# A change to a kernel

A Trainium2 kernel in raw Bass. Each change is traced through the code before it is run; then its result is given, and at the end why.

## The inputs

From the reference program:

~~~python
D_MODEL = 1024
BATCH = 1
SEQ = 1024
DEPTH = 1
CHUNK = 64
PLE_DIM = 256
EPS = 1e-6
LRU_WIDTH = D_MODEL // 2
LRU_BLOCKS = 8
LRU_BLOCK = LRU_WIDTH // LRU_BLOCKS
CONV_WIDTH = 4
LRU_C = 8.0
N_Q_HEADS = 8
N_KV_HEADS = 2
HEAD_DIM = 64
Q_GROUP = N_Q_HEADS // N_KV_HEADS
WINDOW = 128
WINDOW_CHUNKS = WINDOW // CHUNK
ATTN_WIDTH = N_Q_HEADS * HEAD_DIM
KV_WIDTH = N_KV_HEADS * HEAD_DIM
MIX_WIDTH = LRU_WIDTH + ATTN_WIDTH
IN_WIDTH = 2 * LRU_WIDTH + ATTN_WIDTH + 2 * KV_WIDTH
D_FF = 4 * D_MODEL
NEG_INF = -1e30
kernel_name = "hymba_rglru_swa_sink_alibi_block"
_drawn_inputs = setup_inputs
def setup_inputs(seed: int = 0) -> dict:
    key = jax.random.key(seed)
    ks = jax.random.split(key, 24)
    f32 = jnp.float32
    def nrm(k, shape, scale):
        return jax.random.normal(k, shape, f32) * scale
    def gain(k, shape):
        return 1.0 + 0.05 * jax.random.normal(k, shape, f32)
    a0 = jax.random.uniform(ks[10], (DEPTH, LRU_WIDTH), f32, 0.9, 0.999)
    base = a0 ** (1.0 / LRU_C)
    lam = jnp.log(base) - jnp.log1p(-base)
    return {
        "x": nrm(ks[0], (BATCH, SEQ, D_MODEL), 1.0),
        "p": nrm(ks[1], (DEPTH, BATCH, SEQ, PLE_DIM), 1.0),
        "g_mix": gain(ks[2], (DEPTH, D_MODEL)),
        "w_in": nrm(ks[3], (DEPTH, D_MODEL, IN_WIDTH), D_MODEL ** -0.5),
        "w_conv": nrm(ks[4], (DEPTH, CONV_WIDTH, LRU_WIDTH), CONV_WIDTH ** -0.5),
        "b_conv": nrm(ks[5], (DEPTH, LRU_WIDTH), 0.02),
        "w_lru_a": nrm(ks[6], (DEPTH, LRU_BLOCKS, LRU_BLOCK, LRU_BLOCK), LRU_BLOCK ** -0.5),
        "b_lru_a": nrm(ks[7], (DEPTH, LRU_WIDTH), 0.02),
        "w_lru_i": nrm(ks[8], (DEPTH, LRU_BLOCKS, LRU_BLOCK, LRU_BLOCK), LRU_BLOCK ** -0.5),
        "b_lru_i": nrm(ks[9], (DEPTH, LRU_WIDTH), 0.02),
        "lru_lambda": lam,
        "sinks": nrm(ks[11], (DEPTH, N_Q_HEADS), 0.5),
        "g_lru_out": gain(ks[12], (DEPTH, LRU_WIDTH)),
        "g_attn_out": gain(ks[13], (DEPTH, ATTN_WIDTH)),
        "w_out": nrm(ks[14], (DEPTH, MIX_WIDTH, D_MODEL), MIX_WIDTH ** -0.5),
        "g_ffn": gain(ks[15], (DEPTH, D_MODEL)),
        "w_ff1": nrm(ks[16], (DEPTH, D_MODEL, D_FF), D_MODEL ** -0.5),
        "w_ff2": nrm(ks[17], (DEPTH, D_FF, D_MODEL), D_FF ** -0.5),
        "g_ple": gain(ks[18], (DEPTH, D_MODEL)),
        "w_ple_gate": nrm(ks[19], (DEPTH, D_MODEL, D_MODEL), D_MODEL ** -0.5),
        "w_ple_proj": nrm(ks[20], (DEPTH, PLE_DIM, D_MODEL), PLE_DIM ** -0.5),
        "g_final": gain(ks[21], (D_MODEL,)),
    }
def setup_inputs(seed=0):
    import zlib
    import numpy as np
    out = dict(_drawn_inputs(seed))
    spreads = {}
    factors = {'b_lru_a': 21.369, 'b_lru_i': 8.0, 'g_ple': 25.929}
    for name, (base, spread) in spreads.items():
        noise = np.random.default_rng([zlib.crc32(name.encode()), seed]).standard_normal(out[name].shape)
        drawn = base * np.exp(spread * noise) if base else spread * noise
        out[name] = __import__('jax').numpy.asarray(drawn.astype(out[name].dtype))
    for name, factor in factors.items():
        out[name] = (out[name] * factor).astype(out[name].dtype)
    return out
~~~

## The kernel

This version passes the check below. Parts that the changes do not touch are left out, as marked.

~~~python
from contextlib import ExitStack
import numpy as np
import concourse.bass as bass
from concourse import mybir
F32 = mybir.dt.float32
F32R = mybir.dt.float32r
ALU = mybir.AluOpType
ACT = mybir.ActivationFunctionType
AX = mybir.AxisListType
P = 128
SEQ = 1024
D = 1024
KD = D // P
HALF = SEQ // 2
LRU = D // 2
LT = LRU // P
ATT = D // 2
HD = 64
NQ, NKV = 8, 2
CHUNK = 64
# ... lines 21 to 26 left out
UNITS = SEQ // (2 * CHUNK)
PAD = CHUNK
# ... lines 29 to 31 left out
IN_PIECES = IN_W // 256
# ... lines 33 to 38 left out
IN_GROUPS = 4 * IN_PIECES
L_GROUPS = 16
A_GROUPS = 16
L0 = IN_GROUPS
A0 = L0 + L_GROUPS
# ... lines 44 to 55 stand in the diff
                  ("lru_lambda", LT), ("g_lru_out", LT), ("g_attn_out", LT), ("g_ffn", KD), ("g_ple", KD),
                  ("g_final", KD), ("sinks", 8)):
    VEC[_name] = slice(sum(v.stop - v.start for v in VEC.values()), sum(v.stop - v.start for v in VEC.values()) + _n)
NVEC = sum(v.stop - v.start for v in VEC.values())
def build(nc, x, p, vectors, gates_w, w_in, w_out, w_ff1, w_ff2, w_ple_gate, w_ple_proj, alibi, out):
    ctx = ExitStack()
    with ctx:
        KB = 1024
        base = -(-(nc.sbuf_base) // 32) * 32
        def at(name, offset, shape, dt=F32):
            return nc.alloc_sbuf_tensor_at(name, shape, dt, offset=base + offset)
        def sem(name):
            return ctx.enter_context(nc.semaphore(name))
        XT, HH, HL, WH, WL, ST = 0, 32 * KB, 64 * KB, 96 * KB, 112 * KB, 128 * KB
        T, Y, G, Q = 144 * KB, 160 * KB, 176 * KB, 192 * KB
        KV = 208 * KB
        xT = at("xT", XT, [P, KD, SEQ])
# ... lines 73 to 78 left out
        sq = at("sq", T, [P, RING, HALF])
        acc = at("acc", T + 4 * KB, [P, SEQ])
# ... lines 81 to 86 left out
        r_lru = at("r_lru", G + 4 * KB, [P, SEQ])
# ... lines 88 to 102 left out
        pT_lo = at("pT_lo", T + 8 * KB, [P, 2, SEQ], F32R)
        pw_hi = at("pw_hi", Q, [P, PIECE], F32R)
        pw_lo = at("pw_lo", Q + 8 * KB, [P, PIECE], F32R)
        gt = at("gt", G, [P, 2, HALF])
# ... lines 107 to 113 stand in the diff
                            ("nsink", [P, 8]), ("eps", [P, 1]),
                            ("lam", [P, 6, LT]), ("nmax", [P, 2, 8]), ("smax", [P, 2, 8]),
# ... lines 116 to 118 left out
        r_mix, ident, ones, vec = (small[n] for n in ("r_mix", "ident", "ones", "vec"))
        nsink, eps, lam = (small[n] for n in ("nsink", "eps", "lam"))
        nmax, smax, esink, den = (small[n] for n in ("nmax", "smax", "esink", "den"))
        (v_mix, v_conv, v_bconv, v_ba, v_bi, v_lam, v_lru, v_att, v_ffn, v_ple, v_fin, sink) = (
            vec[:, VEC[n]] for n in VEC)
        c_tanh, c_exp = lam[:, 4, :], lam[:, 5, :]
        bank = [ctx.enter_context(nc.psum_tensor(f"bank{i}", [P, HALF], F32)) for i in range(8)]
# ... lines 126 to 132 stand in the diff
            sem(n) for n in ("main_done", "gates_done", "ss_done", "vt_done", "s_done", "pt_done", "o_done",
                             "ff1_done", "ff2_done", "gate_done", "ple_done"))
# ... lines 135 to 151 stand in the diff
            return H_FFN + 8 * (k // 4) + 4 * hf + k % 4
        def q_tile(j, hf):
            return qT[:, hf * 8:(hf + 1) * 8, j, :]
# ... lines 155 to 158 left out
        def main_bank(g):
# ... lines 160 to 162 left out
            if g - L0 < OUT_BANKS:
                return bank[i], max(q for q in range(L0) if q % IN_BANKS == i)
            return bank[i], g - OUT_BANKS
        def piece_free(eng, n):
            if n < IN_PIECES:
# ... lines 168 to 173 stand in the diff
            def load_x(i):
                hf, k = i // 4, 2 * (i % 4)
                sp.dma_start(xT[:, k:k + 2, half(hf)], x.rearrange("(k p) t -> p k t", p=P)[:, k:k + 2, half(hf)]
                             ).then_inc(x_in[i], 16)
            def load_half(s, src):
                if s >= STAGES:
                    sp.wait_ge(w_split, s - STAGES + 1)
                sp.dma_start(stage[:, s % STAGES, :], src).then_inc(stage_in[s % STAGES], 16)
# ... lines 182 to 184 left out
            sp.dma_start(vec[:, :], vectors).then_inc(vec_in, 16)
# ... lines 186 to 192 left out
            for n in range(1, IN_PIECES):
                load_piece(n, w_in, n)
                if n == 1:
                    sp.dma_start(gate_w[:, :, :, :], gates_w).then_inc(gatew_in, 16)
            load_piece(IN_PIECES, w_out, 0)
            sp.wait_ge(y_done, LT)
            sp.dma_start(bias[:, :], alibi).then_inc(bias_in, 16)
            for i in range(1, OUT_PIECES):
                load_piece(IN_PIECES + i, w_out, i)
            with sp.Fori(0, FF_BLOCKS) as b:
                for i in range(4):
                    s0 = 2 * FF_FIRST + i
                    sp.wait_ge(w_split, 4 * b + (s0 - STAGES + 1))
                    sp.dma_start(stage[:, s0 % STAGES, :], (w_ff1 if i < 2 else w_ff2)[b, i % 2]
                                 ).then_inc(stage_in[s0 % STAGES], 16)
            for i in range(9):
                if i == 1:
# ... lines 210 to 221 stand in the diff
            pool.memset(ones[:, :], 1.0).then_inc(consts, 1)
            pool.memset(eps[:, :], EPS).then_inc(consts, 1)
# ... lines 224 to 226 left out
            def low(s, dst=None):
                n = s // 2
                pool.wait_ge(w_high, s + 1)
# ... lines 230 to 260 stand in the diff
                low(2 * n + 1)
                if n == 5:
                    sums(SS_LRU, sq, acc)
                    sums(SS_LRU + 1, sq, acc)
# ... lines 265 to 273 stand in the diff
                    low(2 * 9 + 1)
                if p_ + 2 < UNITS:
                    probs(p_ + 2)
            sums(SS_ATT, sq, acc)
# ... lines 278 to 293 left out
            for s in (s0, s0 + 1):
                o = (s % 2) * HP
                low(s, (pw_lo[:, o:o + HP], pw_hi[:, o:o + HP]))
            low(s0 + 2)
            low(s0 + 3)
# ... lines 299 to 310 stand in the diff
                pe.matmul(o, whi, hh, start=first, stop=False)
                pe.matmul(o, whi, hl, start=False, stop=False)
                return pe.matmul(o, wlo, hh, start=False, stop=last)
            def group(g, n, kt, m, hf, k_h, h_first, ready):
# ... lines 315 to 317 left out
                if before is not None:
                    pe.wait_ge(main_free, before + 1)
# ... lines 320 to 331 left out
            def first_groups(hf):
                g = 2 * hf
                for k in range(KD):
# ... lines 335 to 337 left out
                    for m in range(2):
                        c = k * 256 + m * P
                        last = passes(bank[g + m][:, :], w_hi[:, 0, c:c + P], w_lo[:, 0, c:c + P],
# ... lines 341 to 346 stand in the diff
                    pe.wait_ge(rms_done, n)
                pe.matmul(bank[b][:, :], ones[:, :], total[:, half(n % 2)], start=True, stop=True
                          ).then_inc(ss_done, 1)
            def gates(j):
                pe.wait_ge(gatew_in, 16)
                pe.wait_ge(conv_done, j + 1)
                for hf in range(2):
                    for i in range(2):
# ... lines 355 to 357 left out
                        else:
                            pe.wait_ge(rms_done, SS_MIX + 2)
                        pe.matmul(bank[b][:, :], gate_w[:, i, j, :], lru_x[:, half(hf)], start=True, stop=True
                                  ).then_inc(gates_done, 1)
            def turn_v(i):
                pe.wait_ge(main_free, 4 * 4 + 4)
                pe.wait_ge(pads_ready, 2)
                if i >= 2:
                    pe.wait_ge(vt_read, i - 1)
# ... lines 367 to 387 left out
            def turn_p(u):
                pe.wait_ge(p_ready, u + 1)
                for g in range(NKV):
                    if u >= 1:
                        pe.wait_ge(pt0_read if g == 0 else pt1_read, u)
                    else:
                        pe.wait_ge(vt_read, 4)
# ... lines 395 to 398 left out
            def values(u):
                pe.wait_ge(pt0_read, u + 1)
                pe.wait_ge(pt1_read, u + 1)
                if u >= 1:
                    pe.wait_ge(o_read, u)
                else:
                    pe.wait_ge(main_free, L0)
# ... lines 406 to 410 left out
                                         start=True, stop=True)
                last.then_inc(o_done, 1)
# ... lines 413 to 428 stand in the diff
                    scores(0)
            scores(1)
            for u in range(UNITS):
                for i in range(2):
                    g = 2 * u + i
                    n, hf, m = g // 8, (g % 8) // 4, g % 4
                    group(L0 + g, IN_PIECES + n, LT, m, hf, 0, H_LRU + 4 * hf if n == 0 and m == 0 else None,
                          g % 8 == 0)
                    if i == 0:
# ... lines 438 to 453 stand in the diff
            def ff1(b, hf, m):
                j = 2 * hf + m
                if j == 0:
                    pe.wait_ge(w_split, 4 * b + 2 * (FF_FIRST + 1))
                pe.wait_ge(relu_done, 4 * b + (j + 1))
# ... lines 459 to 464 left out
            def ff2(b):
                pe.wait_ge(w_split, 4 * b + 2 * (FF_FIRST + 2))
                for hf in range(2):
                    pe.wait_ge(u_ready, 4 * b + (2 * hf + 2 + RING_FREE))
                    for m in range(KD):
                        q = KD * hf + m
                        o = bank[4 + q % 4][:, :]
                        pe.wait_ge(y_added, 16 * b + (q + 1))
                        for k in range(2):
                            c = k * D + m * P
                            hh, hl = u_hi[:, k, half(hf)], u_lo[:, k, half(hf)]
                            last = passes(o, w_hi[:, n2, c:c + P], w_lo[:, n2, c:c + P], hh, hl, k == 0, k == 1)
                        last.then_inc(ff2_done, 1)
# ... lines 478 to 484 stand in the diff
                    if hf == 0:
                        pe.wait_ge(main_free, MAIN_GROUPS - 1 + m)
# ... lines 487 to 489 left out
            pe.wait_ge(rms_done, SS_FFN + 2)
# ... lines 491 to 496 left out
            pe.wait_ge(relu_done, 4 + 4 * FF_BLOCKS)
            def gate(hf, i, m):
                n = GATE_FIRST + (0 if hf == 0 and i == 0 else 1 + i + 4 * hf)
                q = KD * hf + 2 * i + m
                if q >= 2:
                    pe.wait_ge(gate_scaled, q - 1)
# ... lines 503 to 512 left out
            def project(hf, m):
# ... lines 514 to 516 left out
                if m == 0:
                    pe.wait_ge(pp_ready, 2 * hf + 2)
                if q >= 2:
                    pe.wait_ge(x_gated, 2 * (q - 2) + 1)
# ... lines 521 to 526 left out
            for hf in range(2):
                for i in range(GATE_PIECES):
                    for m in range(2):
                        gate(hf, i, m)
                        if hf == 0 and i == 0 and m == 0:
                            pe.wait_ge(y_added, 4 + 16 * FF_BLOCKS)
                            sum_rows(SS_PLE, acc2, 4)
                    for m in range(2):
                        project(hf, 2 * i + m)
                    if hf == 0 and i == 1:
# ... lines 537 to 543 stand in the diff
                n = s // 2
                act.wait_ge(stage_in[s % STAGES], stage_count(s))
                o = (s % 2) * HP
                hi = w_hi[:, slot(n), o:o + HP] if dst is None else dst
                act.activation(hi, stage[:, s % STAGES, :], ACT.Copy).then_inc(w_high, 1)
            def stage_count(s):
                return 16 * (s // STAGES + 1)
            def split_high(i, src, scale, k, hf):
                dst = h_hi[:, k, half(hf)]
                if H_ATT <= i < H_FFN:
                    dst = by_chunk(dst)
                if scale is None:
                    act.activation(dst, src, ACT.Copy).then_inc(h_high, 1)
                else:
                    act.activation(dst, src, ACT.Copy, scale=scale).then_inc(h_high, 1)
            def square(q, ring, src):
                if q >= RING:
                    act.wait_ge(sq_used, q - RING + 1)
                dst = ring[:, q % RING, :]
                if SQ_BY[SS_LRU + 1] <= q < SQ_BY[SS_ATT + 1]:
                    dst = by_chunk(dst)
                act.activation(dst, src, ACT.Square).then_inc(sq_done, 1)
            def root(n, b, dst, width):
                act.wait_ge(ss_done, n + 1)
# ... lines 568 to 573 stand in the diff
                    if k % 2 == 0:
                        act.wait_ge(x_in[4 * hf + k // 2], 16)
                    split_high(H_MIX + KD * hf + k, xT[:, k, half(hf)], v_mix[:, k:k + 1], k, hf)
# ... lines 577 to 591 stand in the diff
                    for i, (dst, bv) in enumerate(((lru_r, v_ba), (lru_i, v_bi))):
# ... lines 593 to 598 stand in the diff
                act.activation(lru_r[:, :], lru_r[:, :], ACT.Exp, scale=c_exp[:, j:j + 1]).then_inc(lru_exp, 1)
            for g in range(IN_GROUPS):
# ... lines 601 to 606 left out
                if g in GATE_AT:
                    lru_gates(GATE_AT.index(g))
                if g - 1 in GATE_AT:
# ... lines 610 to 626 stand in the diff
                    act.wait_ge(state_done, LT)
                    act.activation(v_win[:, 4 * i:4 * i + 4, :], bank[6 + i % 2][:, :].rearrange(
                        "p (c d) -> p c d", d=P), ACT.Copy).then_inc(vt_read, 1)
            def exps(u):
                act.wait_ge(max_done, u + 1)
                for i in range(8):
                    e = prob[:, u % 2, i * P:(i + 1) * P]
                    act.activation(e, e, ACT.Exp, bias=nmax[:, u % 2, i:i + 1],
                                   accum_out=den[:, u % 2, i:i + 1]).then_inc(exp_done, 1)
                act.activation(esink[:, u % 2, :], smax[:, u % 2, :], ACT.Exp).then_inc(exp_done, 1)
            def lru_high(hf):
                act.wait_ge(main_done, IN_GROUPS - 2 + 2 * hf)
                for j in range(LT):
                    act.wait_ge(y_normed, 4 * hf + j + 1)
                    split_high(H_LRU + 4 * hf + j, yl[:, j, half(hf)], None, j, hf)
# ... lines 642 to 651 stand in the diff
                    act.wait_ge(o_done, u)
                act.activation(probT[:, 0:512], bank[6][:, :], ACT.Copy).then_inc(pt0_read, 1)
                if u == 4:
                    piece_free(act, 7)
                    high(2 * 9)
# ... lines 657 to 677 stand in the diff
                if k == 0:
# ... lines 679 to 682 left out
            def ffn_square(k, hf):
                act.wait_ge(main_free, A0 + 8 * (k // 4) + 4 * hf + k % 4 + 1)
# ... lines 685 to 726 left out
            def ple_high(hf):
                for k in range(KD):
                    act.wait_ge(y_added, 4 + 16 * (FF_BLOCKS - 1) + KD * hf + k + 1)
# ... lines 730 to 744 left out
            def sigmoid(q):
                act.wait_ge(gate_scaled, q + 1)
                act.activation(gt[:, q % 2, :], gt[:, q % 2, :], ACT.Sigmoid).then_inc(gate_sig, 1)
            def final_square(q):
# ... lines 749 to 758 stand in the diff
                if q == 4:
# ... lines 760 to 767 stand in the diff
            chained = [0]
# ... lines 769 to 772 left out
            def split_low(i, src, scale, k, hf):
                dve.wait_ge(h_high, i + 1)
                o, hi = h_lo[:, k, half(hf)], h_hi[:, k, half(hf)]
                if H_ATT <= i < H_FFN:
                    o, hi = by_chunk(o), by_chunk(hi)
                if scale is None:
                    dve.tensor_tensor(o, src, hi, ALU.subtract).then_inc(h_ready, 1)
                else:
                    dve.scalar_tensor_tensor(out=o, in0=src, scalar=scale, in1=hi, op0=ALU.mult,
                                             op1=ALU.subtract).then_inc(h_ready, 1)
            def invert(n, dst):
                dve.wait_ge(rms_done, n + 1)
                link(dve.reciprocal(dst[:, half(n % 2)], dst[:, half(n % 2)]))
            def evac(g):
                n, hf, m = g // 4, (g % 4) // 2, g % 2
                dve.wait_ge(main_done, g + 1)
                if n < 2:
                    dst = yl[:, 2 * n + m, half(hf)]
                elif n < 4:
                    dst = gl[:, 2 * (n - 2) + m, half(hf)]
                elif n == 4:
                    dst = (kT, vT)[m][:, PAD + hf * HALF:PAD + (hf + 1) * HALF]
                else:
                    dst = q_tile(2 * (n - 5) + m, hf)
                src, r = main_bank(g)[0][:, :], r_mix[:, half(hf)]
                if n >= 5:
                    src, r = by_chunk(src), by_chunk(r)
                dve.tensor_tensor(dst, src, r, ALU.mult).then_inc(main_free, 1)
            def decay():
# ... lines 802 to 811 left out
                link(dve.tensor_scalar(e, v_lam, -1.0, 0.0, ALU.mult, ALU.max))
                link(dve.scalar_tensor_tensor(out=s, in0=s, scalar=2.0, in1=e, op0=ALU.mult, op1=ALU.add))
                dve.tensor_scalar(c_tanh, s, 4.0, None, ALU.mult).then_inc(dve_chain, 1)
                chained[0] += 1
                dve.wait_ge(dve_chain, chained[0])
                dve.tensor_scalar(c_exp, s, -8.0, None, ALU.mult).then_inc(lam_ready, 1)
            def conv(j):
                if j >= 1:
                    dve.wait_ge(state_done, j)
                link(dve.tensor_scalar(lru_x[:, :], yl[:, j, :], v_conv[:, 12 + j:13 + j], v_bconv[:, j:j + 1],
                                       ALU.mult, ALU.add))
                for s in (1, 2, 3):
                    c = 4 * (3 - s) + j
                    ins = dve.scalar_tensor_tensor(out=lru_x[:, s:], in0=yl[:, j, 0:SEQ - s],
                                                   scalar=v_conv[:, c:c + 1], in1=lru_x[:, s:],
                                                   op0=ALU.mult, op1=ALU.add)
                    if s < 3:
                        link(ins)
                    else:
                        ins.then_inc(conv_done, 1)
# ... lines 832 to 841 left out
            def states(j):
                dve.wait_ge(lru_root, j + 1)
                link(dve.tensor_tensor(lru_x[:, :], lru_x[:, :], lru_u[:, :], ALU.mult))
                dve.tensor_tensor_scan(yl[:, j, :], lru_r[:, :], lru_x[:, :], 0.0, ALU.mult, ALU.add
                                       ).then_inc(state_done, 1)
            dve.memset(kT[:, 0:PAD], 0.0).then_inc(pads_ready, 1)
            dve.memset(vT[:, 0:PAD], 0.0).then_inc(pads_ready, 1)
# ... lines 849 to 865 stand in the diff
                dve.wait_ge(state_done, j + 1)
                dve.tensor_tensor(yl[:, j, :], yl[:, j, :], gl[:, j, :], ALU.mult).then_inc(y_done, 1)
            def norm_y(hf):
                invert(SS_LRU + hf, r_lru)
                for j in range(LT):
                    dve.wait_ge(sq_done, SQ_BY[SS_LRU + hf] - 3 + j)
                    dve.scalar_tensor_tensor(out=yl[:, j, half(hf)], in0=yl[:, j, half(hf)],
                                             scalar=v_lru[:, j:j + 1], in1=r_lru[:, half(hf)],
                                             op0=ALU.mult, op1=ALU.mult).then_inc(y_normed, 1)
            def low_y(hf):
                for j in range(LT):
                    dve.wait_ge(y_normed, 4 * hf + j + 1)
                    split_low(H_LRU + 4 * hf + j, yl[:, j, half(hf)], None, j, hf)
            def softmax_front(u):
                if u >= 2:
                    dve.wait_ge(pt_done, 2 * (u - 1))
                s = prob[:, u % 2, :]
                for g in range(NKV):
                    dve.wait_ge(s_done, 2 * u + g + 1)
                    dve.scalar_tensor_tensor(
                        out=s[:, g * 512:(g + 1) * 512].rearrange("p (c k) -> p c k", c=2),
                        in0=bank[4 + g][:, :].rearrange("p (c k) -> p c k", c=2), scalar=HD ** -0.5,
                        in1=bias[:, g * 256:(g + 1) * 256].unsqueeze(1).to_broadcast([P, 2, 256]),
                        op0=ALU.mult, op1=ALU.add).then_inc(s_read, 1)
                dve.wait_ge(s_read, 2 * u + 2)
                blocks = s.rearrange("p (b k) -> p b k", k=P)
                if u == 0:
                    for g in range(NKV):
                        link(dve.memset(s[:, g * 512:g * 512 + 256].rearrange("p (a k) -> p a k", a=2)[:, :, 0:PAD],
                                        NEG_INF))
                nm, sm = nmax[:, u % 2, :], smax[:, u % 2, :]
                link(dve.tensor_reduce(nm, blocks, AX.X, ALU.max))
                link(dve.scalar_tensor_tensor(out=nm, in0=nm, scalar=-1.0, in1=nsink[:, :], op0=ALU.mult,
                                              op1=ALU.min))
                dve.tensor_tensor(sm, sink, nm, ALU.add).then_inc(max_done, 1)
            def softmax_sum(u):
                dve.wait_ge(exp_done, 9 * (u + 1))
                d = den[:, u % 2, :]
                link(dve.tensor_tensor(d, d, esink[:, u % 2, :], ALU.add))
                dve.reciprocal(d, d).then_inc(den_done, 1)
            def read_o(u):
                dve.wait_ge(o_done, u + 1)
                dve.tensor_copy(qT[:, 2 * u:2 * u + 2, :, :],
                                bank[3][:, :].rearrange("p (c j q) -> p c j q", c=2, q=CHUNK)).then_inc(o_read, 1)
            def add_l(g):
                n, hf, m = g // 8, (g % 8) // 4, g % 4
# ... lines 912 to 943 stand in the diff
                if u + 1 < UNITS:
# ... lines 945 to 949 left out
                dve.tensor_copy(probT[:, 512:1024], bank[7][:, :]).then_inc(pt1_read, 1)
# ... lines 951 to 959 stand in the diff
            def add_a(g):
                n, hf, m = g // 8, (g % 8) // 4, g % 4
                dve.wait_ge(main_done, A0 + g + 1)
                s = scaled[:, g % 2, :]
# ... lines 964 to 970 stand in the diff
                add_a(g)
            invert(SS_ATT + 1, r_mix)
# ... lines 973 to 983 left out
            dve.sem_inc(u_sq, RING_FREE)
            dve.sem_inc(u_ready, RING_FREE)
            dve.sem_inc(u_high, RING_FREE)
            def hidden(b, j):
                hf, m = j // 2, j % 2
                dve.wait_ge(ff1_done, 4 * b + (j + 1))
                dve.wait_ge(u_high, 4 * b + (j - 1 + RING_FREE))
# ... lines 991 to 1001 left out
            def add_ff(b, q):
                hf, m = q // KD, q % KD
                dve.wait_ge(ff2_done, 16 * b + (q + 1))
                dst = xT[:, m, half(hf)]
# ... lines 1006 to 1033 left out
            def gate_scale(q):
                hf, m = q // KD, q % KD
                dve.wait_ge(gate_done, q + 1)
                if q >= 2:
                    dve.wait_ge(x_gated, 2 * (q - 1))
                dve.tensor_tensor(gt[:, q % 2, :], bank[q % 2][:, :], r_mix[:, half(hf)], ALU.mult
                                  ).then_inc(gate_scaled, 1)
            def gate_add(q):
                hf, m = q // KD, q % KD
                dve.wait_ge(gate_sig, q + 1)
                dve.wait_ge(ple_done, q + 1)
                dve.tensor_tensor(gt[:, q % 2, :], bank[2 + q % 2][:, :], gt[:, q % 2, :], ALU.mult
                                  ).then_inc(x_gated, 1)
# ... lines 1047 to 1058 stand in the diff
                    for k in range(4, KD):
                        split_low(H_PLE + KD + k, xT[:, k, half(1)], v_ple[:, k:k + 1], k, 1)
# ... lines 1061 to 1065 left out
                if q == KD + 4:
                    invert(SS_FIN, r_fin)
# ... lines 1068 to 1076 stand in the diff
    f = {n: np.asarray(a) for n, a in inputs.items()}
    def pieces(w, kt):
# ... lines 1079 to 1121 left out
~~~

## The check

Each version is built for the chip and then run in the instruction-level simulator with its race detector on. The run must end, and the outputs must be finite and agree with the reference within bounds. A version can fail by a data race, a semaphore race, a deadlock, NaN or inf, wrong values, a read of memory that it has not written, or a refusal by the build. The simulator fills memory that was never written with NaN and refuses most reads of bytes that still belong to an earlier tile.

## Change 1, to the kernel above

~~~diff
--- before.py
+++ after.py
@@ -44,12 +44,14 @@
 MAIN_GROUPS = A0 + A_GROUPS
 IN_BANKS = 4
 OUT_BANKS = 3
-GATE_AT = [4, 7, 10, 13]
+GATE_AT = [5, 9, 13, 17]
 H_MIX, H_LRU, H_ATT, H_FFN, H_PLE = 0, 16, 24, 32, 48
 SS_MIX, SS_LRU, SS_ATT, SS_FFN, SS_PLE, SS_FIN = 0, 2, 4, 6, 8, 10
 SQ_TILES = [8, 8, 4, 4, 4, 4, 8, 8, 8, 8, 8, 8]
 SQ_BY = [sum(SQ_TILES[:n + 1]) for n in range(len(SQ_TILES))]
 RING = 2
+POOL_OUT, DVE_OUT = (5, 6, 7), (0, 1, 2, 3, 4)
+OUT_ORDER = (0, 5, 1, 2, 6, 3, 4, 7)
 RING_FREE = 2
 VEC = {}
 for _name, _n in (("g_mix", KD), ("w_conv", 4 * LT), ("b_conv", LT), ("b_lru_a", LT), ("b_lru_i", LT),
@@ -107,7 +109,7 @@
         r_fin = at("r_fin", KV, [P, SEQ])
         sq2 = at("sq2", G + 4 * KB, [P, RING, HALF])
         acc2 = at("acc2", KV + 4 * (PAD + SEQ), [P, SEQ])
-        o_ring = at("o_ring", Y + 8 * KB, [P, 4, HALF])
+        o_ring = at("o_ring", Y, [P, KD, HALF])
         at_byte = KV + 2 * 4 * (PAD + SEQ)
         small = {}
         for name, shape in (("r_mix", [P, SEQ]), ("ident", [P, P]), ("ones", [P, P]), ("vec", [P, NVEC]),
@@ -126,7 +128,8 @@
         x_in = [sem(f"x_in{i}") for i in range(8)]
         stage_in = [sem(f"stage_in{i}") for i in range(STAGES)]
         vec_in, gatew_in, bias_in, p_in = sem("vec_in"), sem("gatew_in"), sem("bias_in"), sem("p_in")
-        out_done = [sem(f"out_done{i}") for i in range(4)]
+        out_ready = [sem(f"out_ready{k}") for k in range(KD)]
+        out_done = [sem(f"out_done{k}") for k in range(KD)]
         consts, w_split, sq_used, p_ready, pool_chain = (
             sem(n) for n in ("consts", "w_split", "sq_used", "p_ready", "pool_chain"))
         main_done, gates_done, ss_done, vt_done, s_done, pt_done, o_done, ff1_done, ff2_done, gate_done, ple_done = (
@@ -135,17 +138,18 @@
         w_high, h_high, sq_done, rms_done, lam_exp, gates_sig, lru_tanh, lru_exp, lru_root = (
             sem(n) for n in ("w_high", "h_high", "sq_done", "rms_done", "lam_exp", "gates_sig", "lru_tanh",
                              "lru_exp", "lru_root"))
-        gelu_done, vt_read, exp_done, pt0_read, u_high, pp_high, gate_sig = (
-            sem(n) for n in ("gelu_done", "vt_read", "exp_done", "pt0_read", "u_high", "pp_high", "gate_sig"))
+        gelu_done, vt_read, exp_done, pt0_read, u_high, pp_high, gate_sig, x_scaled = (
+            sem(n) for n in ("gelu_done", "vt_read", "exp_done", "pt0_read", "u_high", "pp_high", "gate_sig",
+                             "x_scaled"))
         dve_chain, lam_abs, lam_ready, h_ready, main_free, conv_done, lru_m2, state_done = (
             sem(n) for n in ("dve_chain", "lam_abs", "lam_ready", "h_ready", "main_free", "conv_done", "lru_m2",
                              "state_done"))
         y_done, y_normed, s_read, max_done, den_done, pt1_read, o_read, pads_ready = (
             sem(n) for n in ("y_done", "y_normed", "s_read", "max_done", "den_done", "pt1_read", "o_read",
                              "pads_ready"))
-        relu_done, u_sq, u_ready, y_added, pp_ready, gate_scaled, x_gated, out_ready = (
+        relu_done, u_sq, u_ready, y_added, pp_ready, gate_scaled, x_gated, fin_ready = (
             sem(n) for n in ("relu_done", "u_sq", "u_ready", "y_added", "pp_ready", "gate_scaled", "x_gated",
-                             "out_ready"))
+                             "fin_ready"))
         def half(hf):
             return slice(hf * HALF, (hf + 1) * HALF)
         def ffn_number(k, hf):
@@ -168,6 +172,18 @@
                 eng.wait_ge(main_done, 4 * (n + 1))
             else:
                 eng.wait_ge(main_done, IN_GROUPS + 8 * (n - IN_PIECES + 1))
+        def add_square(eng, n, i, ring, total):
+            q = SQ_BY[n] - SQ_TILES[n] + i
+            if n >= 2 and i == 0:
+                eng.wait_ge(ss_done, n - 1)
+            eng.wait_ge(sq_done, q + 1)
+            if q >= 1:
+                eng.wait_ge(sq_used, q)
+            dst, src = total[:, half(n % 2)], ring[:, q % RING, :]
+            if i == 0:
+                eng.tensor_copy(dst, src).then_inc(sq_used, 1)
+            else:
+                eng.tensor_tensor(dst, dst, src, ALU.add).then_inc(sq_used, 1)
         block = ctx.enter_context(nc.Block())
         @block.sync
         def _(sp):
@@ -210,12 +226,12 @@
                     load_piece(GATE_FIRST + i, w_ple_proj, 0)
                 else:
                     load_piece(GATE_FIRST + i, w_ple_gate, (0 if i == 0 else i - 1) % GATE_PIECES)
-            for q in range(2 * KD):
-                hf, k = q // KD, q % KD
-                sp.wait_ge(out_ready, q + 1)
-                sp.dma_start(out[k * P:(k + 1) * P, half(hf)], o_ring[:, q % 4, :]).then_inc(out_done[q % 4], 16)
-            for i in range(4):
-                sp.wait_ge(out_done[i], 16 * 2 * KD // 4)
+            for hf in range(2):
+                for k in range(KD) if hf == 0 else OUT_ORDER:
+                    sp.wait_ge(out_ready[k], hf + 1)
+                    sp.dma_start(out[k * P:(k + 1) * P, half(hf)], o_ring[:, k, :]).then_inc(out_done[k], 16)
+            for k in range(KD):
+                sp.wait_ge(out_done[k], 2 * 16)
         @block.gpsimd
         def _(pool):
             pool.memset(ident[:, :], 0.0).then_inc(pool_chain, 1)
@@ -230,31 +246,16 @@
                 o = (s % 2) * HP
                 lo, hi = (w_lo[:, slot(n), o:o + HP], w_hi[:, slot(n), o:o + HP]) if dst is None else dst
                 pool.tensor_tensor(lo, stage[:, s % STAGES, :], hi, ALU.subtract).then_inc(w_split, 1)
-            def add_square(n, i, ring, total):
-                q = SQ_BY[n] - SQ_TILES[n] + i
-                if n >= 2 and i == 0:
-                    pool.wait_ge(ss_done, n - 1)
-                pool.wait_ge(sq_done, q + 1)
-                dst, src = total[:, half(n % 2)], ring[:, q % RING, :]
-                if i == 0:
-                    pool.tensor_copy(dst, src).then_inc(sq_used, 1)
-                else:
-                    pool.wait_ge(sq_used, q)
-                    pool.tensor_tensor(dst, dst, src, ALU.add).then_inc(sq_used, 1)
             def sums(n, ring, total):
                 for i in range(SQ_TILES[n]):
-                    add_square(n, i, ring, total)
+                    add_square(pool, n, i, ring, total)
             def probs(u):
                 pool.wait_ge(den_done, u + 1)
                 e = prob[:, u % 2, :].rearrange("p (b k) -> p b k", k=P)
                 pool.tensor_tensor(e, e, den[:, u % 2, :].unsqueeze(2).to_broadcast([P, 8, P]),
                                    ALU.mult).then_inc(p_ready, 1)
-            for i in range(KD):
-                add_square(SS_MIX, i, sq, acc)
-                if i in (0, 3):
-                    low(i // 3)
-            low(2)
-            low(3)
+            for s in range(4):
+                low(s)
             sums(SS_MIX + 1, sq, acc)
             for n in range(2, IN_PIECES):
                 low(2 * n)
@@ -265,9 +266,9 @@
             low(2 * 7)
             low(2 * 7 + 1)
             probs(0)
+            probs(1)
             low(2 * 8)
             low(2 * 8 + 1)
-            probs(1)
             for p_ in range(8):
                 if p_ == 4:
                     low(2 * 9)
@@ -299,12 +300,17 @@
             sums(SS_PLE + 1, sq2, acc2)
             for q in range(2 * KD):
                 if q >= 2:
-                    add_square(SS_FIN + (q - 2) // KD, (q - 2) % KD, sq2, acc2)
+                    add_square(pool, SS_FIN + (q - 2) // KD, (q - 2) % KD, sq2, acc2)
                 if q % 2 == 1 and q // 2 < 6:
                     low(2 * (GATE_FIRST + 3 + q // 2))
                     low(2 * (GATE_FIRST + 3 + q // 2) + 1)
-            for q in (KD - 2, KD - 1):
-                add_square(SS_FIN + 1, q, sq2, acc2)
+            add_square(pool, SS_FIN + 1, KD - 2, sq2, acc2)
+            pool.wait_ge(x_scaled, KD)
+            pool.wait_ge(fin_ready, 1)
+            for k in POOL_OUT:
+                pool.wait_ge(out_done[k], 16)
+                pool.tensor_tensor(o_ring[:, k, :], xT[:, k, half(1)], r_fin[:, half(1)], ALU.mult
+                                   ).then_inc(out_ready[k], 1)
         @block.tensor
         def _(pe):
             def passes(o, whi, wlo, hh, hl, first, last):
@@ -341,6 +347,8 @@
                                       h_hi[:, k, half(hf)], h_lo[:, k, half(hf)], k == 0, k == KD - 1)
                         if k == KD - 1:
                             last.then_inc(main_done, 1)
+                    if hf == 1 and k == 1:
+                        sum_rows(SS_MIX, acc, 7)
             def sum_rows(n, total, b):
                 pe.wait_ge(sq_used, SQ_BY[n])
                 if n >= 1:
@@ -413,16 +421,14 @@
             pe.wait_ge(consts, 3)
             first_groups(0)
             first_groups(1)
-            sum_rows(SS_MIX, acc, 7)
+            sum_rows(SS_MIX + 1, acc, 7)
             for g in range(4, IN_GROUPS):
                 n, hf, m = g // 4, (g % 4) // 2, g % 2
                 group(g, n, KD, m, hf, 0, None, g % 4 == 0)
-                if g == 4:
-                    sum_rows(SS_MIX + 1, acc, 7)
                 if g in GATE_AT:
                     gates(GATE_AT.index(g))
-                if g in (20, 21):
-                    sum_rows(SS_LRU + g - 20, acc, 5)
+                if g in (22, 23):
+                    sum_rows(SS_LRU + g - 22, acc, 5)
                 if 21 <= g < 25:
                     turn_v(g - 21)
                 if g == 26:
@@ -438,16 +444,16 @@
                         turn_p(u)
                         if u + 2 < UNITS:
                             scores(u + 2)
+                if u == UNITS - 1:
+                    pe.wait_ge(s_read, 2 * UNITS)
+                    sum_rows(SS_ATT, acc, 4)
                 values(u)
             for g in range(A_GROUPS):
                 n, hf, m = g // 8, (g % 8) // 4, g % 4
                 group(A0 + g, IN_PIECES + 2 + n, LT, m, hf, LT, H_ATT + 4 * hf if n == 0 and m == 0 else None,
                       g % 8 == 0)
-                if g == 0:
-                    pe.wait_ge(o_read, UNITS)
-                    sum_rows(SS_ATT, acc, 3)
                 if g == 2:
-                    sum_rows(SS_ATT + 1, acc, 3)
+                    sum_rows(SS_ATT + 1, acc, 5)
                 if g == 14:
                     sum_rows(SS_FFN, acc, 7)
             n1, n2 = FF_FIRST % 2, (FF_FIRST + 1) % 2
@@ -478,7 +484,7 @@
             pe.sem_inc(relu_done, 4)
             pe.sem_inc(y_added, 4)
             pe.wait_ge(rms_done, SS_ATT + 2)
-            pe.wait_ge(s_read, 2 * UNITS)
+            pe.wait_ge(o_read, UNITS)
             for hf in range(2):
                 pe.wait_ge(h_ready, ffn_number(KD - 1, hf) + 1)
                 for m in range(2):
@@ -537,7 +543,13 @@
                         sum_rows(SS_PLE + 1, acc2, 4)
                     if hf == 1 and i == 1:
                         sum_rows(SS_FIN, acc2, 4)
-            sum_rows(SS_FIN + 1, acc2, 4)
+            n = SS_FIN + 1
+            pe.wait_ge(sq_used, SQ_BY[n] - 1)
+            pe.wait_ge(rms_done, n)
+            pe.matmul(bank[4][:, :], ones[:, :], acc2[:, half(1)], start=True, stop=False)
+            pe.wait_ge(sq_done, SQ_BY[n])
+            pe.matmul(bank[4][:, :], ones[:, :], sq2[:, (SQ_BY[n] - 1) % RING, :], start=False, stop=True
+                      ).then_inc(ss_done, 1)
         @block.scalar
         def _(act):
             def high(s, dst=None):
@@ -568,6 +580,7 @@
                 act.activation(dst[:, half(n % 2)], bank[b][:, :], ACT.Sqrt, bias=eps[:, 0:1],
                                scale=1.0 / width).then_inc(rms_done, 1)
             act.wait_ge(consts, 3)
+            act.activation(lam[:, 2, :], ones[:, 0:LT], ACT.Square)
             act.wait_ge(vec_in, 16)
             for hf in range(2):
                 for k in range(KD):
@@ -577,15 +590,15 @@
                     square(KD * hf + k, sq, xT[:, k, half(hf)])
                     if hf == 0 and k in (1, 4):
                         high(k // 4)
+                    if hf == 1 and k == 3:
+                        root(SS_MIX, 7, r_mix, D)
                 if hf == 0:
                     high(2)
                     high(3)
-            root(SS_MIX, 7, r_mix, D)
             root(SS_MIX + 1, 7, r_mix, D)
             act.wait_ge(lam_abs, 1)
             act.activation(lam[:, 1, :], lam[:, 0, :], ACT.Exp, scale=-1.0).then_inc(lam_exp, 1)
             def lru_gates(j):
-                act.wait_ge(lam_ready, 1)
                 if j >= 1:
                     act.wait_ge(state_done, j)
                 for hf in range(2):
@@ -593,6 +606,7 @@
                         act.wait_ge(gates_done, 4 * j + 2 * hf + i + 1)
                         act.activation(dst[:, half(hf)], bank[4 + 2 * hf + i][:, :], ACT.Sigmoid,
                                        bias=bv[:, j:j + 1]).then_inc(gates_sig, 1)
+                act.wait_ge(lam_ready, 1)
                 act.wait_ge(gates_sig, 4 * j + 4)
                 act.activation(lru_u[:, :], lru_r[:, :], ACT.Tanh, scale=c_tanh[:, j:j + 1]).then_inc(lru_tanh, 1)
                 act.wait_ge(lru_tanh, j + 1)
@@ -610,17 +624,17 @@
                     j = GATE_AT.index(g - 1)
                     act.wait_ge(lru_m2, j + 1)
                     act.activation(lru_u[:, :], lru_u[:, :], ACT.Sqrt).then_inc(lru_root, 1)
-                if g in (14, 17):
-                    for j in (2 * (g == 17), 2 * (g == 17) + 1):
-                        act.wait_ge(main_free, 12 if g == 14 else 16)
+                if g in (15, 18):
+                    for j in (2 * (g == 18), 2 * (g == 18) + 1):
+                        act.wait_ge(main_free, 12 if g == 15 else 16)
                         act.activation(gl[:, j, :], gl[:, j, :], ACT.Gelu_apprx_tanh).then_inc(gelu_done, 1)
-                if g in (18, 19):
-                    hf = g - 18
+                if g in (20, 21):
+                    hf = g - 20
                     for j in range(LT):
                         act.wait_ge(y_done, j + 1)
                         square(SQ_BY[SS_LRU + hf] - 4 + j, sq, yl[:, j, half(hf)])
-                if g in (21, 22):
-                    root(SS_LRU + g - 21, 5, r_lru, LRU)
+                if g in (22, 23):
+                    root(SS_LRU + g - 22, 5, r_lru, LRU)
                 if 21 <= g < 25:
                     i = g - 21
                     act.wait_ge(vt_done, i + 1)
@@ -642,10 +656,10 @@
             lru_high(0)
             exps(0)
             lru_high(1)
+            exps(1)
             piece_free(act, 6)
             high(2 * 8)
             high(2 * 8 + 1)
-            exps(1)
             for u in range(UNITS):
                 act.wait_ge(pt_done, 2 * u + 1)
                 if u >= 1:
@@ -657,21 +671,20 @@
                     high(2 * 9 + 1)
                 if u + 2 < UNITS:
                     exps(u + 2)
-                if u >= 4:
-                    j = u - 4
-                    act.wait_ge(o_read, 4)
-                    split_high(H_ATT + j, q_tile(j, 0), v_att[:, j:j + 1], LT + j, 0)
-                    square(SQ_BY[SS_ATT] - 4 + j, sq, q_tile(j, 0))
+                if u in (5, 6):
+                    for j in (2 * (u - 5), 2 * (u - 5) + 1):
+                        split_high(H_ATT + j, q_tile(j, 0), v_att[:, j:j + 1], LT + j, 0)
+                        square(SQ_BY[SS_ATT] - 4 + j, sq, q_tile(j, 0))
+            root(SS_ATT, 4, r_mix, ATT)
             piece_free(act, 8)
             high(2 * 10)
             high(2 * 10 + 1)
             act.wait_ge(o_read, UNITS)
             for j in range(LT):
                 split_high(H_ATT + 4 + j, q_tile(j, 1), v_att[:, j:j + 1], LT + j, 1)
-            root(SS_ATT, 3, r_mix, ATT)
             for j in range(LT):
                 square(SQ_BY[SS_ATT + 1] - 4 + j, sq, q_tile(j, 1))
-            root(SS_ATT + 1, 3, r_mix, ATT)
+            root(SS_ATT + 1, 5, r_mix, ATT)
             act.dma_start(pT[:, :, :], p.rearrange("(k q) t -> q k t", q=P)).then_inc(p_in, 16)
             def ffn_high(k, hf):
                 act.wait_ge(main_free, A0 + 8 * (k // 4) + 4 * hf + k % 4 + 1)
@@ -749,10 +762,16 @@
                 hf, k = q // KD, q % KD
                 act.wait_ge(x_gated, 2 * (q + 1))
                 square(SQ_BY[SS_FIN + hf] - 8 + k, sq2, xT[:, k, half(hf)])
+            def final_scale(q):
+                act.wait_ge(sq_done, SQ_BY[SS_FIN] + q - KD + 1)
+                act.activation(xT[:, q - KD, half(1)], xT[:, q - KD, half(1)], ACT.Copy,
+                               scale=v_fin[:, q - KD:q - KD + 1]).then_inc(x_scaled, 1)
             for q in range(2 * KD):
                 sigmoid(q)
                 if q >= 2:
                     final_square(q - 2)
+                if q >= KD + 2:
+                    final_scale(q - 2)
                 if q % 2 == 1 and q // 2 < 6:
                     act.wait_ge(gate_done, q + 1)
                     gate_high(GATE_FIRST + 3 + q // 2)
@@ -760,8 +779,9 @@
                     root(SS_PLE + 1, 4, r_mix, D)
                 if q == KD + 3:
                     root(SS_FIN, 4, r_fin, D)
-            final_square(2 * KD - 2)
-            final_square(2 * KD - 1)
+            for q in (2 * KD - 2, 2 * KD - 1):
+                final_square(q)
+                final_scale(q)
             root(SS_FIN + 1, 4, r_fin, D)
         @block.vector
         def _(dve):
@@ -849,17 +869,20 @@
             dve.wait_ge(vec_in, 16)
             for k in range(KD):
                 split_low(H_MIX + k, xT[:, k, half(0)], v_mix[:, k:k + 1], k, 0)
+                add_square(dve, SS_MIX, k, sq, acc)
             dve.scalar_tensor_tensor(out=lam[:, 0, :], in0=v_lam, scalar=-1.0, in1=v_lam, op0=ALU.mult,
                                      op1=ALU.max).then_inc(lam_abs, 1)
             link(dve.tensor_scalar(nsink[:, :], sink, -1.0, None, ALU.mult))
             for k in range(KD):
                 split_low(H_MIX + KD + k, xT[:, k, half(1)], v_mix[:, k:k + 1], k, 1)
-            invert(SS_MIX, r_mix)
+                if k == 4:
+                    invert(SS_MIX, r_mix)
             evac(0)
             evac(1)
             invert(SS_MIX + 1, r_mix)
             evac(2)
             evac(3)
+            conv(0)
             decay()
             def multiply_y(j):
                 dve.wait_ge(gelu_done, j + 1)
@@ -912,32 +935,30 @@
                 dve.wait_ge(main_done, L0 + g + 1)
                 dst = xT[:, 4 * n + m, half(hf)]
                 dve.tensor_tensor(dst, main_bank(L0 + g)[0][:, :], dst, ALU.add).then_inc(main_free, 1)
-            for g in range(3, IN_GROUPS - 1):
-                if g > 3:
-                    evac(g)
+            for g in range(4, IN_GROUPS - 1):
+                evac(g)
                 if g - 1 in GATE_AT:
                     decays(GATE_AT.index(g - 1))
                 if g - 2 in GATE_AT:
                     states(GATE_AT.index(g - 2))
-                if g + 1 in GATE_AT:
-                    dve.wait_ge(main_free, min(g + 1, 8))
+                if g + 1 in GATE_AT[1:]:
                     conv(GATE_AT.index(g + 1))
-                if g == 16:
+                if g == 17:
                     multiply_y(0)
                     multiply_y(1)
-                if g == 18:
+                if g == 20:
                     multiply_y(2)
                     multiply_y(3)
-                if g in (23, 24):
-                    norm_y(g - 23)
+                if g in (24, 25):
+                    norm_y(g - 24)
+            low_y(0)
             dve.wait_ge(bias_in, 16)
             dve.wait_ge(y_done, LT)
             softmax_front(0)
             evac(IN_GROUPS - 1)
-            low_y(0)
             softmax_sum(0)
+            softmax_front(1)
             low_y(1)
-            softmax_front(1)
             for u in range(UNITS):
                 if u >= 1:
                     read_o(u - 1)
@@ -951,9 +972,10 @@
                 if u + 2 < UNITS:
                     softmax_front(u + 2)
                 add_l(2 * u + 1)
-                if u >= 4:
-                    j = u - 4
-                    split_low(H_ATT + j, q_tile(j, 0), v_att[:, j:j + 1], LT + j, 0)
+                if u in (5, 6):
+                    for j in (2 * (u - 5), 2 * (u - 5) + 1):
+                        split_low(H_ATT + j, q_tile(j, 0), v_att[:, j:j + 1], LT + j, 0)
+            invert(SS_ATT, r_mix)
             read_o(UNITS - 1)
             for j in range(LT):
                 split_low(H_ATT + 4 + j, q_tile(j, 1), v_att[:, j:j + 1], LT + j, 1)
@@ -964,7 +986,6 @@
                 link(dve.tensor_tensor(s, main_bank(A0 + g)[0][:, :], r_mix[:, half(hf)], ALU.mult))
                 dst = xT[:, 4 * n + m, half(hf)]
                 dve.tensor_tensor(dst, dst, s, ALU.add).then_inc(main_free, 1)
-            invert(SS_ATT, r_mix)
             def ffn_low(k, hf):
                 split_low(ffn_number(k, hf), xT[:, k, half(hf)], v_ffn[:, k:k + 1], k, hf)
             for g in range(4):
@@ -1047,12 +1068,10 @@
                 dve.wait_ge(x_gated, 2 * q + 1)
                 dve.tensor_tensor(xT[:, m, half(hf)], xT[:, m, half(hf)], gt[:, q % 2, :], ALU.add
                                   ).then_inc(x_gated, 1)
-            def out_tile(q):
-                hf, k = q // KD, q % KD
-                if q >= 4:
-                    dve.wait_ge(out_done[q % 4], 16 * (q // 4))
-                dve.scalar_tensor_tensor(out=o_ring[:, q % 4, :], in0=xT[:, k, half(hf)], scalar=v_fin[:, k:k + 1],
-                                         in1=r_fin[:, half(hf)], op0=ALU.mult, op1=ALU.mult).then_inc(out_ready, 1)
+            def out_tile(k):
+                dve.scalar_tensor_tensor(out=o_ring[:, k, :], in0=xT[:, k, half(0)], scalar=v_fin[:, k:k + 1],
+                                         in1=r_fin[:, half(0)], op0=ALU.mult, op1=ALU.mult
+                                         ).then_inc(out_ready[k], 1)
             for q in range(2 * KD):
                 gate_scale(q)
                 if q == 0:
@@ -1068,9 +1087,14 @@
                 if q >= KD + 4:
                     out_tile(2 * (q - KD - 4))
                     out_tile(2 * (q - KD - 4) + 1)
-            invert(SS_FIN + 1, r_fin)
-            for q in range(KD, 2 * KD):
-                out_tile(q)
+            dve.wait_ge(rms_done, SS_FIN + 2)
+            dve.reciprocal(r_fin[:, half(1)], r_fin[:, half(1)]).then_inc(fin_ready, 1)
+            dve.wait_ge(fin_ready, 1)
+            dve.wait_ge(x_scaled, KD)
+            for k in DVE_OUT:
+                dve.wait_ge(out_done[k], 16)
+                dve.tensor_tensor(o_ring[:, k, :], xT[:, k, half(1)], r_fin[:, half(1)], ALU.mult
+                                  ).then_inc(out_ready[k], 1)
 def kernel(**inputs):
     import concourse.bacc as bacc
     from concourse.bass_utils import run_bass_kernel_spmd
~~~

### Trace

1. The hunks in order.
- Constants: `GATE_AT` becomes [5, 9, 13, 17]. New names are `POOL_OUT`, `DVE_OUT` and `OUT_ORDER`.
- `o_ring` grows to 8 tiles of 2 KiB at Y, 16 KiB.
- Semaphores: `out_ready` and `out_done` become 8 each, and `x_scaled` and `fin_ready` are new.
- `add_square` takes an engine, and `sq_used` is waited before the copy too.
- SP: stores go per tile k.
- Pool: the SS_MIX sum is removed, `probs(1)` moves earlier, and the pool makes three final tiles.
- PE: SS_MIX sums in bank 7 inside `first_groups(1)`. SS_LRU sums at g 22 and 23. SS_ATT uses bank 4 and SS_ATT+1 bank 5. The last SS_FIN sum is two accumulating matmuls.
- ACT: an early `Square` into `lam[:, 2, :]`, moved roots, gelu, squares and `exps(1)`, and a new `final_scale`.
- DVE: `add_square` for SS_MIX, an early `invert`, `conv(0)` after `evac(3)`, the `main_free` wait removed from the loop, later `multiply_y` and `norm_y`, and a new output stage.

2. SS_MIX on DVE. Does the ring deadlock? For k=0, DVE runs `split_low` (h_high 1), then waits `sq_done` 1. ACT square q=2 waits `sq_used` 1, which DVE gives after k=0. Square q=7 waits `sq_used` 6, and DVE reaches it in order. For q≥1 the add waits `sq_used` q, so the running sum in `acc` is ordered. The pool starts q=8 with `wait_ge(sq_used, 8)`, so increments of the two engines never mix around one wait. No cycle.

3. SS_MIX root. PE reaches hf=1, k=1 with h tiles 8 and 9, which ACT splits at k=0 and 1. It then waits `sq_used` 8 and writes bank 7. ACT calls `root(SS_MIX)` after k=3. DVE `invert` comes after its k=4 split, which needs ACT's k=4, itself after the root. Progress holds.

4. The removed wait. The old loop held `dve.wait_ge(main_free, min(g + 1, 8))` before each `conv`. For `conv(0)` at g=3 it waited 4. What replaces it?
- `conv(1)` runs at g=8 and reads `yl[:, 1, :]`, from evac(1) and evac(3). `evac(8)` waited `main_done` 9, and group 8 needs bank 0 back through `main_free` 5. It also waits `state_done` 1. Covered.
- `conv(2)` at g=12 reads the products of evac(4) and evac(6), and group 12 needs `main_free` 9. Covered.
- `conv(3)` at g=16 needs evac(5) and evac(7). Covered likewise.

5. `conv(0)`. The new order is `evac(2)`, `evac(3)`, `conv(0)`. With g=2, n=0, hf=1, m=0, `evac(2)` writes `yl[:, 0, half(1)]`, elements 512..1023. `conv(0)` begins with `dve.tensor_scalar(lru_x[:, :], yl[:, j, :], ...)`, which reads all 1024 elements. With j=0 the guard `if j >= 1` skips its only wait. `evac(0)` is followed by `link(dve.reciprocal(...))` in `invert`, which stands between it and the reader. `evac(2)` only does `.then_inc(main_free, 1)`.

6. Can `evac(3)`'s wait close it? It waits `main_done` 4, which `first_groups(1)` increments, and the printed `first_groups` lines show no `main_free` wait. In any case that wait gates `evac(3)` through PE's increments, before any need for `evac(2)` to finish. Nothing after `evac(2)` consumes `main_free` 3. The Trainium skill's page "VectorE: DVE Perf Modes" says the drain does not make a same-engine read-after-write safe without a semaphore; it measured stale reads between consecutive ops, and one intervening op removed them. `evac(3)` is such an op, so silicon values may come out right, but the access pair still has no semaphore edge. The code treats its own engine this way elsewhere: `dve.wait_ge(y_normed, ...)`, `dve.wait_ge(s_read, 2 * u + 2)` and `dve.wait_ge(x_gated, 2 * q + 1)` all wait on DVE's own writes. This pair is unordered on every schedule.

7. Later gates. `turn_v(0)` at g=21 takes bank 6 after `main_free` 20. `evac(19)` follows `decays(3)` at g=18, which depends on ACT's work after the sigmoids, so the `gates(3)` banks have been read. Gelu at g=15 waits 12, and at 18 waits 16. Squares at g=20 follow `multiply_y(2)` and `multiply_y(3)`, with PE free to finish group 20. The order of bank 5 between `root(SS_LRU + 1)` and `scores(0)` rests on omitted lines and is left open.

8. The attention stage. ACT's removed `wait_ge(o_read, 4)`: at u=5 it has passed `exps(7)`, hence `max_done` 8, hence `s_done` from `scores(7)`, which PE issues after `values(4)` waited `o_read` 4. Ordered. Square q=26 at u=6 waits `sq_used` 25. The pool gets there after `probs(7)`, fed by DVE at u=6 without that square. SS_ATT in bank 4 waits `s_read` 16, so all scores have been read.

9. The end stage. The final PE sum takes `acc2` after `sq_used` SQ_BY-1 with start=True, then `sq2` with start=False on the same columns of bank 4. That adds correctly. `final_scale` waits for its square. Pool and DVE wait `x_scaled` 8 and `fin_ready` 1, and each tile waits its `out_done` 16. What else lives in the lower half of Y then is in omitted lines. SP ends at 32 per tile. The ACT `Square` into `lam[:, 2, :]` has no increment. Whether `decay` touches that column is omitted, and DVE has by then seen many later ACT increments from the in-order queue.

10. Weighing. The finding is step 5: `conv(0)` reads `yl[:, 0, 512:1024]` with no semaphore after `evac(2)` writes it, since the `main_free` 4 wait left with the loop hunk. It is met early and on every schedule. Bank 5 and the Y region are only possible and come later. The forecast is that the race detector reports the `evac(2)` write against the `conv(0)` read. What speaks against it is a detector that takes one engine's order as enough.

Verdict before the run: it fails with a data race (chance of passing: 13 in 100).

### Result

The version failed with a data race.

~~~text
RaceCondition: Single-core race (core 0)
READ(yl_62) without proper synchronization with prior op WRITE(yl_62) which is DVE instruction #33, but this READ is only synchronized with DVE instructions through #32.
Prior Instruction I-3982 : DVE TensorTensor wait:S[main_done]>=3 out=[dt.float32@yl_62_set+512:[[4096, 128], [1, 512]]] in=[dt.float32@bank2_set:[[512, 128], [1, 512]], dt.float32@r_mix_88_set+512:[[1024, 128], [1, 512]]] op=AluOpType.mult  update:S[main_free]++1
Current Instruction I-3985 : DVE TensorScalarPtr out=[dt.float32@lru_x_61_set:[[1024, 128], [1, 1024]]] in=[dt.float32@yl_62_set:[[4096, 128], [1, 1024]], dt.float32@vec_91_set+20:[[80, 128], [1, 1]], dt.float32@vec_91_set+24:[[80, 128], [1, 1]]] op0=AluOpType.mult reverse0=False op1=AluOpType.add reverse1=False apply_transpose=False is_tensor_scalar_addr=False is_scalar_tensor_tensor=False is_tensor_tensor_scan=False negate_second_output=False  update:S[dve_chain]++1
~~~

## Trying a fix

Step 5 found this fault: the WRITE(yl_62) with `main_done` 3 and offset +512 is `evac(2)`, and the READ is the first instruction of `conv(0)`. A wait for `main_free` 4 there covers `evac(0)` to `evac(3)`. Step 4 covers the later `conv` calls.

~~~diff
--- before.py
+++ after.py
@@ -883,4 +883,5 @@
             evac(2)
             evac(3)
+            dve.wait_ge(main_free, 4)
             conv(0)
             decay()
~~~

Only the four evacuations have raised `main_free` by then, so the count 4 is reached exactly and orders both halves of `yl[:, 0, :]` before `conv(0)`. DVE waits on its own issued work, so no cycle arises. The remaining risk is a second fault that the early stop hid: what shares Y with the larger `o_ring`, or the `lam[:, 2, :]` column in `decay`, both on left-out lines. A pass is somewhat likelier than not. Chance of passing: 66 in 100.

The patched version failed with a data race.

~~~text
RaceCondition: Single-core race (core 0)
READ(lru_r_58) without proper synchronization with prior op WRITE(sq_56) which is Activation instruction #83, but this READ is only synchronized with Activation instructions through #78.
Prior Instruction I-3337 : ACT Activation wait:S[sq_used]>=15 out=[dt.float32@sq_56_set:[[1024, 128], [1, 512]]] in=[dt.float32@yl_62_set:[[4096, 128], [1, 512]], 0, 1, 0] func=ActivationFunctionType.Square  update:S[sq_done]++1
[cut]
~~~

### A second try, on top of the first

The first fault is gone; one it hid now shows. The prior line's `sq_used` 15 makes it square q=16, ring tile 0, ACT's first at g=20. `sq` and `lru_r` share bytes. The reader's line is cut; it is likely the scan in `states(3)`. The square waits only `y_done` 1, raised by `multiply_y(0)` at g=17, while `GATE_AT` ending in 17 moved `states(3)` from g=15 to g=19. Previously `y_done` 1 implied `state_done` 4. One `state_done` wait before the squares orders `sq`, and `acc` through `sq_done`. Likewise, whether `scores(0)` leaned on `norm_y(1)` preceding `evac(25)`, so that `main_free` implied `root(SS_LRU + 1)` had read bank 5, rests on left-out lines; `norm_y(1)` now follows it. A `rms_done` wait orders that in any case.

~~~diff
--- before.py
+++ after.py
@@ -433,4 +433,5 @@
                     turn_v(g - 21)
                 if g == 26:
+                    pe.wait_ge(rms_done, SS_LRU + 2)
                     scores(0)
             scores(1)
@@ -631,4 +632,5 @@
                 if g in (20, 21):
                     hf = g - 20
+                    act.wait_ge(state_done, LT)
                     for j in range(LT):
                         act.wait_ge(y_done, j + 1)
~~~

The squares at g=20 already need `y_done` 4, which DVE gives after `states(3)`, so the earlier `state_done` wait adds no cycle. `root(SS_LRU + 1)` depends on the PE sum at g=23, before `scores(0)` at g=26, so that wait should be met too. Another hidden fault remains possible in shared regions on left-out lines, chiefly Y under `o_ring`, or the unsignalled `Square` into `lam`. The odds are about even. Chance of passing: 60 in 100.

The patched version passed the check.

The run confirms that the patched version passes; it was not run on a chip. "The square waits only `y_done` 1" is false: the same instruction waits `sq_used` 15, but that count does not follow `states(3)` either. The `state_done` wait closes the second fault, and is redundant at g=21. The `rms_done` wait guesses at left-out lines; no run tested it alone, so it may be more order than needed.

## Why change 1 failed

The first fault's rule comes from its message: DVE queue order does not order a DVE read after a DVE write. In the original kernel, `dve.wait_ge(main_free, min(g + 1, 8))` waited for 4 at g=3 before `conv(0)`.

The second fault's rule is that a tile placed over another tile's bytes needs a wait or an explicit drain that covers the last use of those bytes, where that use and the new one are compute instructions, not both TensorE's. A count raised by other work protects them, where that use is by a compute instruction, only while that use is ordered before the increment, by program order where both are compute instructions of one engine, or by a chain of waits or an explicit drain. In the original, `states(3)` came before `multiply_y(0)`. The reader's line in the second message is cut, so that the reader is the scan in `states(3)` is inferred from the printed code.

The Trainium skill's page on VectorE agrees with the first rule, yet measured that one intervening DVE op removed the stale read. `evac(3)` is such an op, so harm on a chip from the first fault is unclear and was not run.

The trace in hindsight. Step 5 decided the first failure, and step 6 rightly showed that the `main_done` 4 wait does not cover the write. Its sentence that nothing after `evac(2)` consumes `main_free` 3 is too broad: by the bank rule that step 4 uses, PE's group 6 waits for that count. That wait orders nothing before `conv(0)`. The recounts in step 4 hold: `conv(1)`, `conv(2)` and `conv(3)` are covered through `main_free` 5, 9 and 13 at groups 8, 12 and 16.

Step 7 went wrong at the second fault. It said that the squares at g=20 follow `multiply_y(2)` and `multiply_y(3)`. That holds only for j=2 and j=3: the square for j=0 waits for `y_done` 1, and the one for j=1 for `y_done` 2. DVE gives both at g=17, before `states(3)` at g=19. The trace never set the `sq` ring against the LRU tiles on its bytes.

The result settles the doubt in step 10: this detector does not take DVE's own order as enough. The doubts about bank 5 and the lower half of Y rested on left-out lines. For Y, the pass of the patched version shows only that the check found no fault. For bank 5 it does not show whether the order was there without the added `rms_done` wait.

To carry over. When a change moves an instruction or drops a wait in front of it, list every earlier write that it reads, those of its own engine too, and find a completion wait for each. For a write that the other engine did not make itself, a wait on its counter supplies it only if that engine raised the counter after a wait that covers the write, as for `conv(1)` to `conv(3)`. A wait skipped at j=0 supplies nothing there. When work is moved later, check also each tile that shares its bytes: the first count that lets the new writer start must come after the moved work's last use.
